# A change to a kernel

A Trainium2 kernel in raw Bass. Each change is traced through the code before it is run; then its result is given, and at the end why.

## The inputs

From the reference program:

~~~python
D_MODEL = 1024
BATCH = 1
SEQ = 256
DEPTH = 2
MIX_WIDTH = 1024
MIX_A = MIX_WIDTH // 2
MIX_B = MIX_WIDTH - MIX_A
MIX_C = MIX_WIDTH // 2
MIX_D = MIX_WIDTH - MIX_C
MLSTM_HEADS = 4
MLSTM_DH = MIX_A // MLSTM_HEADS
MLSTM_CHUNK = 64
LRU_HEADS = 4
LRU_DH = MIX_B // LRU_HEADS
LRU_CONV = 4
LRU_C = 8.0
S5_GROUP = 16
S5_GROUPS = MIX_C // S5_GROUP
S5_STATE = 64
GLA_HEADS = 4
GLA_DK = 64
GLA_DV = MIX_D // GLA_HEADS
GLA_GATE_RANK = 16
GLA_GATE_TEMP = 16.0
GLA_CHUNK = 64
N_EXPERTS = 64
TOP_K = 8
N_GROUPS = 8
TOPK_GROUPS = 4
D_EXPERT = 256
D_SHARED = 256
ROUTED_SCALE = 2.5
MOE_BLOCK = 128
N_EVEN = (DEPTH + 1) // 2
N_ODD = DEPTH // 2
ALPHA = (2.0 * DEPTH) ** 0.25
BETA = (8.0 * DEPTH) ** -0.25
EPS = 1e-5
F32 = jnp.float32
EVEN_SPLITS = [MIX_A, 2 * MIX_A, 3 * MIX_A, 4 * MIX_A, 4 * MIX_A + 2 * MLSTM_HEADS, 4 * MIX_A + 2 * MLSTM_HEADS + MIX_B]
EVEN_IN = 4 * MIX_A + 2 * MLSTM_HEADS + 2 * MIX_B
kernel_name = 'hybrid_mlstm_rglru_s5_gla_moe_deepnorm'
~~~

The reference program's inputs, by name, type and shape:

~~~text
x: float32 [1, 256, 1024]
ln1_w: float32 [2, 1024]
ln1_b: float32 [2, 1024]
ln2_w: float32 [2, 1024]
ln2_b: float32 [2, 1024]
w_out: float32 [2, 1024, 1024]
w_in_even: float32 [1, 1024, 3080]
mlstm_gate_b: float32 [1, 8]
mlstm_norm_w: float32 [1, 512]
lru_conv_w: float32 [1, 4, 512]
lru_conv_b: float32 [1, 512]
lru_wa: float32 [1, 4, 128, 128]
lru_ba: float32 [1, 512]
lru_wx: float32 [1, 4, 128, 128]
lru_bx: float32 [1, 512]
lru_lambda: float32 [1, 512]
w_in_odd: float32 [1, 1024, 2064]
s5_lam_re: float32 [1, 32, 64]
s5_lam_im: float32 [1, 32, 64]
s5_b_re: float32 [1, 32, 64, 16]
s5_b_im: float32 [1, 32, 64, 16]
s5_c_re: float32 [1, 32, 16, 64]
s5_c_im: float32 [1, 32, 16, 64]
s5_d: float32 [1, 512]
s5_log_dt: float32 [1, 32]
s5_glu_w: float32 [1, 512, 512]
s5_glu_b: float32 [1, 512]
gla_gate_w: float32 [1, 16, 256]
gla_gate_b: float32 [1, 256]
gla_norm_w: float32 [1, 512]
router_w: float32 [2, 1024, 64]
router_bias: float32 [2, 64]
exp_w_gate: float32 [2, 64, 1024, 256]
exp_w_up: float32 [2, 64, 1024, 256]
exp_w_down: float32 [2, 64, 256, 1024]
sh_w_gate: float32 [2, 1024, 256]
sh_w_up: float32 [2, 1024, 256]
sh_w_down: float32 [2, 256, 1024]
~~~

## The kernel

This version passes the check below. Parts that the changes do not touch are left out, as marked.

~~~python
import numpy as np
from contextlib import ExitStack
import concourse.bass as bass
from concourse import mybir
F32 = mybir.dt.float32
BF16 = mybir.dt.bfloat16
FR = mybir.dt.float32r
I32 = mybir.dt.int32
ALU = mybir.AluOpType
ACT = mybir.ActivationFunctionType
AX = mybir.AxisListType
P = 128
D = 1024
SEQ = 256
TT = SEQ // P
KC = D // P
NH = 4
DK = 64
LC = 64
NT = 16
NE = 64
NG = 8
TOPK = 8
TOPK_GROUPS = 4
DE = 256
JE = DE // P
CAP = 32
MAX_PASS = P // CAP
NSLOT = 4
OCT = 8
PAIRS = NE // 2
ALPHA = 4.0 ** 0.25
EPS = 1e-5
ROUTED_SCALE = 2.5
EW = KC * DE
BIG = 1e30
class Chain:
    def __init__(self, eng, sem):
        self.eng, self.sem, self.n = eng, sem, 0
    def link(self, ins):
        self.n += 1
        ins.then_inc(self.sem, 1)
        self.eng.wait_ge(self.sem, self.n)
class Banks:
    def __init__(self, tiles, full, done_a, done_d, jobs, fixed, turns=8, turn=0):
        self.tiles, self.full_sem, self.done = tiles, full, {"a": done_a, "d": done_d}
        self.jobs, last, count = {}, {}, {"a": 0, "d": 0}
        for i, (name, reader) in enumerate(jobs):
            b = fixed[name] if name in fixed else turn % turns
            turn += name not in fixed
            if reader:
                count[reader] += 1
            self.jobs[name] = (b, i + 1, reader, count.get(reader, 0), last.get(b))
            last[b] = name
    def tile(self, name):
        return self.tiles[self.jobs[name][0]]
    def full(self, name):
        return self.full_sem, self.jobs[name][1]
    def read(self, name):
        _, _, reader, n, _ = self.jobs[name]
        return self.done[reader], n
    def wait_free(self, pe, name):
        before = self.jobs[name][4]
        if before:
            pe.wait_ge(*self.read(before))
def build(nc, A, out, stages=("mix0", "moe0", "mix1", "moe1")):
    ctx = ExitStack()
    with ctx:
        def next_offset():
            return -(-nc.sbuf_base // 32) * 32
        def sb(name, shape, dt=F32):
            return ctx.enter_context(nc.sbuf_tensor(name, shape, dt))
        def sem(name):
            return ctx.enter_context(nc.semaphore(name))
        def sems(prefix, names):
            return {n: sem(f"{prefix}{n}") for n in names.split()}
        ew = sb("expert_weights", [P, NSLOT, 3 * EW])
# ... lines 78 to 96 left out
        bank = [ctx.enter_context(nc.psum_tensor(f"bank{i}", [P, 512], F32)) for i in range(8)]
# ... lines 98 to 158 left out
        S = sems("s_", "x_loaded x_loaded1 consts dve_chain act_chain pool_chain h_ready alpha_once out_stored "
                 "ln_stats ln_std")
        LN = [sems(f"ln{k}_", "params") for k in range(4)]
        MO = [sems(f"moe{l}_", "router_in tA tD hT_a hT_d rank_next sh_gu sh_silu sh_hidden halves halves_sb scores_psum scores "
# ... lines 163 to 173 left out
            MO[l]["second_part"] = sem(f"moe{l}_second_part")
            MO[l]["last_part"] = sem(f"moe{l}_last_part")
            MO[l]["gu_part"] = sem(f"moe{l}_gu_part")
        ring_in = [sem(f"ring_in{i}") for i in range(2)]
        ring = []
        def ring_add(name, parts):
            ring.append((name, parts))
# ... lines 181 to 206 left out
        def slot_of(name):
            return wring[:, ring_no[name] % 2, :]
# ... lines 209 to 212 left out
        def octet_tokens(l, v, c):
            if v == 0:
                flat = slot_of(f"sh_gu{l}")[:, c * 512:(c + 1) * 512]
            elif c < KC // 2:
                flat = hT[:, 2 * c:2 * c + 2, :].rearrange("p c s -> p (c s)")
            else:
                flat = octet_high[:, c - KC // 2, :]
            return flat.rearrange("p (e t s) -> p e t s", e=OCT, t=TT)
        def ring_free(name):
            l = int(name[-1])
            if name.startswith("sh"):
                return MO[l]["gu_full"], PAIRS - OCT // 2
            if name == LAST_OUT[l]:
                return (M0, M1)[l]["out_full"], 2 * TT
            return (B0, B1)[l].full(LAST_READER[name])
        LAST_OUT = ("out_a0", "out_b1")
        LAST_READER = {"xb0": "xb1", "k0": "k1", "q0": "q1", "v0": "v1", "gb0": "gb1", "o0": "o1", "out_b0": "out3",
                       "u1": "u1", "qk1": "qk1", "v1": "v1", "r1": "r1", "glu1": "gl1", "out_a1": "out3"}
        def ring_load(sp, n):
            if n >= 2:
                sp.wait_ge(*ring_free(ring[n - 2][0]))
            for off, c, w, src in ring[n][1]:
                sp.dma_start(wring[:, n % 2, off:off + c * w].rearrange("p (c w) -> p c w", w=w), src)\
                  .then_inc(ring_in[n % 2], 16)
        def ring_arrived(eng, name):
            n = ring_no[name]
            parts = sum(len(ring[m][1]) for m in range(n + 1) if m % 2 == n % 2)
            eng.wait_ge(ring_in[n % 2], 16 * parts)
        def ew_gu(s, c):
            return ew[:, s, 0:2 * EW].rearrange("p (w c f) -> p w c f", w=2, c=KC)[:, :, c, :]
        def ew_d(s):
            return ew[:, s, 2 * EW:3 * EW].rearrange("p (j n) -> p j n", j=JE)
        stage_no = {st: k for k, st in enumerate(stages)}
        block = ctx.enter_context(nc.Block())
        def wait_h(eng, st, t=TT - 1):
            k = stage_no[st]
            if k == 0:
                eng.wait_ge(S["x_loaded"], 32)
                eng.wait_ge(S["x_loaded1"], 16)
            else:
                eng.wait_ge(S["h_ready"], TT * (k - 1) + t + 1)
        def expert_load(sp, m, l, e, s):
            src_g = A["exp_w_gate"][l, e].rearrange("(p c) f -> p (c f)", c=KC)
            src_u = A["exp_w_up"][l, e].rearrange("(p c) f -> p (c f)", c=KC)
            sp.dma_start(ew[:, s, 0:EW], src_g).then_inc(m["gu_in"][s // 2], 16)
            sp.dma_start(ew[:, s, EW:2 * EW], src_u).then_inc(m["gu_in"][s // 2], 16)
        def expert_chunks(sp, l, e, s, chunks, landed):
            lo, hi = chunks[0] * DE, (chunks[-1] + 1) * DE
            src_g = A["exp_w_gate"][l, e].rearrange("(p c) f -> p (c f)", c=KC)
            src_u = A["exp_w_up"][l, e].rearrange("(p c) f -> p (c f)", c=KC)
            sp.dma_start(ew[:, s, lo:hi], src_g[:, lo:hi]).then_inc(landed, 16)
            sp.dma_start(ew[:, s, EW + lo:EW + hi], src_u[:, lo:hi]).then_inc(landed, 16)
        def down_half(sp, l, e, s, part, landed):
            src = A["exp_w_down"][l, e].rearrange("(p j) n -> p j n", j=JE)
            sp.dma_start(ew_d(s)[:, :, part * 512:(part + 1) * 512], src[:, :, part * 512:(part + 1) * 512])\
              .then_inc(landed, 16)
        def down_src(l, e):
            return A["exp_w_down"][l, e].rearrange("(p j) n -> p (j n)", j=JE)
        def sp_ln_params(sp, k, w, b):
            if k:
                sp.wait_ge(S["h_ready"], TT * k)
            sp.dma_start(lnw[:, :], w.partition_broadcast(P)).then_inc(LN[k]["params"], 16)
            sp.dma_start(lnb[:, :], b.partition_broadcast(P)).then_inc(LN[k]["params"], 16)
# ... lines 276 to 309 left out
        def sp_mix1(sp, npass):
            k = stage_no["mix1"]
            sp.wait_ge(MO[0]["y_parts"], npass * PAIRS)
            sp.dma_start(ws1[:, 6144:9216], A["s5_c"][:, 0:3072]).then_inc(M1["c_in"], 16)
            ring_load(sp, ring_no["u1"])
# ... lines 315 to 333 left out
        def first_load(sp, m, l, s):
            expert_load(sp, m, l, s, s)
            sp.dma_start(ew[:, s, 2 * EW:3 * EW], down_src(l, s)).then_inc(m["d_in"][s // 2], 16)
        LATE_SLOTS = ((2, 3), (3,))
        LN_INPUT = {"mix0": M0["out_full"], "mix1": M1["out_full"], "moe0": MO[0]["acc_full"], "moe1": MO[1]["acc_full"]}
        LAST_PARTS = ((0, 0, D), (1, 0, 512), (1, 512, D))
        def sp_moe(sp, l):
# ... lines 341 to 355 left out
            sp_ln_params(sp, k, A["ln2_w"][l], A["ln2_b"][l])
            def refill(base, it, u):
                sp.wait_ge(m["gu_full"], (base - 1) * 2 + u + 1)
                for s in (2 * u, 2 * u + 1):
                    expert_load(sp, m, l, it * NSLOT + s, s)
                sp.wait_ge(m["y_hi_full"], (base - 1) * 2 + u + 1)
                for s in (2 * u, 2 * u + 1):
                    sp.dma_start(ew[:, s, 2 * EW:3 * EW], down_src(l, it * NSLOT + s)).then_inc(m["d_in"][u], 16)
            def first_refill(ps):
                for part, (chunks, landed) in enumerate(((range(0, 2), m["gu_in"][0]), (range(2, 4), m["second_part"]))):
                    sp.wait_ge(m["gu_part"], 2 * ps + part + 1)
                    for s in range(2):
                        expert_chunks(sp, l, NSLOT + s, s, chunks, landed)
                sp.wait_ge(m["gu_full"], ps * PAIRS + 1)
                for s in range(2):
                    expert_chunks(sp, l, NSLOT + s, s, range(4, KC), m["last_part"])
                sp.wait_ge(m["y_hi_full"], ps * PAIRS + 1)
                for s in range(2):
                    sp.dma_start(ew[:, s, 2 * EW:3 * EW], down_src(l, NSLOT + s)).then_inc(m["d_in"][0], 16)
            def last_refill(ps):
                sp.wait_ge(m["gu_full"], ps * PAIRS + PAIRS - 2)
                for chunks, landed in ((range(0, 4), m["gu_in"][1]), (range(4, KC), m["second_part"])):
                    for s in (2, 3):
                        expert_chunks(sp, l, NE - NSLOT + s, s, chunks, landed)
                sp.wait_ge(m["y_hi_full"], ps * PAIRS + PAIRS - 2)
                for part, landed in enumerate((m["d_in"][1], m["last_part"])):
                    for s in (2, 3):
                        down_half(sp, l, NE - NSLOT + s, s, part, landed)
            def refills(ps):
                first_refill(ps)
                refill(ps * (NE // NSLOT) + 1, 1, 1)
                with sp.Fori(2, NE // NSLOT - 1) as it:
                    for u in range(2):
                        refill(ps * (NE // NSLOT) + it, it, u)
                refill(ps * (NE // NSLOT) + NE // NSLOT - 1, NE // NSLOT - 1, 0)
                last_refill(ps)
            refills(0)
            sp.wait_ge(m["npass"], 1)
            npass = sp.value_load(npass_i[0:1, 0:1], min_val=1, max_val=MAX_PASS)
            with sp.If(npass > 1):
                with sp.Fori(1, npass) as ps:
                    for u in range(2):
                        refill(ps * (NE // NSLOT), 0, u)
                    refills(ps)
            return npass
        def view(off, *shape, base=ws):
            n = int(np.prod(shape))
            v = base[:, off:off + n]
            if len(shape) == 2:
                v = v.rearrange("p (a b) -> p a b", a=shape[0])
            if len(shape) == 3:
                v = v.rearrange("p (a b c) -> p a b c", a=shape[0], b=shape[1])
            return v
        DH = 128
# ... lines 410 to 415 left out
        V = dict(views)
# ... lines 417 to 422 left out
        B0 = Banks(bank, M0["full"], M0["done_a"], M0["done_d"],
# ... lines 424 to 429 left out
                   {"out0": 0, "out1": 1, "out2": 2, "out3": 3, "yT0": 4, "yT1": 5, "G": 4, "gate_sum": 3}, turn=4)
        ws1 = ew[:, :, :].rearrange("p s n -> p (s n)")
        s5_room = ws1
        S5C = SEQ // 4
# ... lines 434 to 442 left out
        W = dict(views)
# ... lines 444 to 468 left out
        def _(sp):
# ... lines 470 to 472 left out
            for st in stages:
# ... lines 474 to 477 left out
                if st.startswith("moe"):
                    npass = sp_moe(sp, int(st[-1]))
            for i, (t, lo, hi) in enumerate(LAST_PARTS):
                sp.wait_ge(S["h_ready"], TT * (len(stages) - 1) + i + 1)
                sp.dma_start(out[0, t * P:(t + 1) * P, lo:hi], h[:, t, lo:hi]).then_inc(S["out_stored"], 16)
            sp.wait_ge(S["out_stored"], 16 * len(LAST_PARTS))
        N_CONSTS = 11
# ... lines 485 to 517 left out
        def pool_mix1(pool, chain):
# ... lines 519 to 525 left out
            for b in range(2):
                part = W["att"].rearrange("p h t s -> p (h t) s")[b * LC:(b + 1) * LC, :, b * LC:(b + 1) * LC]
                nc.gpsimd.affine_select(out=part, in_=part, compare_op=ALU.is_ge, fill=0.0, base=0,
                                        pattern=[[0, NH * TT], [1, LC]], channel_multiplier=-1)\
                         .then_inc(M1["masked"], 1)
                pool.wait_ge(M1["masked"], b + 1)
        def pool_moe(pool, l):
            m = MO[l]
            pool.wait_ge(S["h_ready"], TT * stage_no[f"moe{l}"])
            nc.gpsimd.tensor_copy(alpha_once, alpha[:, :]).then_inc(S["alpha_once"], 1)
            for t in range(TT):
                pool.wait_ge(m["top_parts"], t + 1)
                nc.gpsimd.tensor_tensor(h_low[l][:, t, :, :], h[:, t, :].rearrange("p (q c) -> p c q", c=KC),
                                        h_top[:, t, :, :], ALU.subtract).then_inc(m["low_part"], 1)
# ... lines 540 to 577 left out
        def warm_up(pe, b, count):
            for _ in range(count):
                nc.tensor.matmul(bank[b][:, 0:P], ident[:, :], ident[:, :], start=True, stop=True)
        def keep_clock(pe, b, count):
            for _ in range(count):
                nc.tensor.matmul(bank[b][:, 0:SEQ], ident[:, :], hT[:, 0, :], start=True, stop=True)
        def channel_half(pe, B, w, name, i, a):
            if a == 0:
                B.wait_free(pe, f"{name}{i}")
            for c in range(KC):
                last = nc.tensor.matmul(B.tile(f"{name}{i}")[:, a * SEQ:(a + 1) * SEQ],
                                        w[:, c, (2 * i + a) * P:(2 * i + a + 1) * P], hT[:, c, :],
                                        start=(c == 0), stop=(c == KC - 1))
            return last
        def channel_major(pe, B, w, name, i):
            channel_half(pe, B, w, name, i, 0)
            channel_half(pe, B, w, name, i, 1).then_inc(B.full_sem, 1)
        def token_major(pe, B, w, name, t):
            B.wait_free(pe, f"{name}{t}")
            for c in range(KC):
                last = nc.tensor.matmul(B.tile(f"{name}{t}")[:, :], hT[:, c, t * P:(t + 1) * P], w[:, c, :],
                                        start=(c == 0), stop=(c == KC - 1))
            last.then_inc(B.full_sem, 1)
        def ring_view(name, chunks=KC):
            return slot_of(name).rearrange("p (c n) -> p c n", c=chunks)
        def pe_direct(pe, qs):
            pe.wait_ge(M1["c_in"], 16)
            pe.wait_ge(M1["tables"], 1)
            for q in qs:
                for w in range(2):
                    for j in range(4):
                        out = bank[1][32 * j:32 * j + 32, q * 96:(q + 1) * 96].rearrange("p (k c) -> p k c", k=3)
                        last = nc.tensor.matmul(out, W["bbar"][:, w, 4 * j + q, :], W["cmat"][:, 0:3, w, 4 * j + q, :],
                                                start=(q == 0 and w == 0), stop=(w == 1), skip_group_check=True)
            if 3 in qs:
                last.then_inc(M1["direct"], 1)
        def turned_rows(i):
            return hT[:, 4 * (i % 2):4 * (i % 2) + 4, (i // 2) * P:(i // 2 + 1) * P]
        def u_rows(pe, t):
            for c in range(KC):
                nc.tensor.matmul(B1.tile("u0")[:, t * P:(t + 1) * P], ring_view("u1")[:, c, 0:P], hT[:, c, t * P:(t + 1) * P],
                                 start=(c == 0), stop=(c == KC - 1), skip_group_check=True)
        def low_part(pe, B, t):
            for c in range(KC):
                lo = 32 * (c % 4)
                last = nc.tensor.matmul(B.tile("low")[lo:lo + 32, t * P:(t + 1) * P], wgate[:, c, :],
                                        hT[:, c, t * P:(t + 1) * P], start=(c < 4), stop=(c >= 4), skip_group_check=True)
            return last
        def pe_transposes(pe, B, st):
            for t in range(TT):
# ... lines 628 to 637 left out
                for b in range(2):
                    for c in range(4):
                        last = nc.tensor.transpose(B.tile(f"T{2 * t + b}")[:, c * P:(c + 1) * P],
# ... lines 641 to 646 left out
            for b in range(4):
                pe.wait_ge(*B.read(f"T{b}"))
        def pe_out_first(pe, B, M, l, mixT, part):
            ring_arrived(pe, f"out_{part}{l}")
            w = ring_view(f"out_{part}{l}", 4)
            m0 = 4 * (part == "b")
            for t in range(TT):
                for n in range(2):
# ... lines 655 to 661 left out
                    last.then_inc(B.full_sem, 1)
        def pe_out_last(pe, B, M, l, mixT, part):
            ring_arrived(pe, f"out_{part}{l}")
            w = ring_view(f"out_{part}{l}", 4)
# ... lines 666 to 676 left out
        def pe_mix0(pe):
            B = B0
            quarters = wring[:, 0, :].rearrange("p (a c w) -> p a c w", a=4, c=KC)
            def first_part(i, a):
                for c in range(KC):
                    last = nc.tensor.matmul(B.tile(f"xb{i}")[:, a * SEQ:(a + 1) * SEQ], quarters[:, 2 * i + a, c, :],
                                            hT[:, c, :], start=(c == 0), stop=(c == KC - 1))
                return last
# ... lines 685 to 687 left out
            for c in range(KC):
                lo = 32 * (c % 4)
                last = nc.tensor.matmul(B.tile("gates")[lo:lo + 32, 0:SEQ], wgate[:, c, :], hT[:, c, :],
# ... lines 691 to 695 left out
            for g in range(2):
                last = nc.tensor.matmul(B.tile("gate_sum")[32 * g:32 * g + NH, 0:SEQ], fold8[:, g * NH:(g + 1) * NH],
# ... lines 698 to 703 left out
            nc.tensor.transpose(B.tile("G")[:, 0:P], hslot[:, 0:P], ident[:, :]).then_inc(B.full_sem, 1)
# ... lines 705 to 711 left out
            for i, row in enumerate((0, 5)):
                for t in range(TT):
                    last = nc.tensor.transpose(B.tile("cols")[:, (i * TT + t) * NH:(i * TT + t + 1) * NH],
# ... lines 715 to 718 left out
            for a in range(2):
                for i in range(2):
                    hd = 2 * i + a
                    group = slice(32 * i, 32 * i + NH)
                    last = nc.tensor.matmul(B.tile(f"bc{i}")[:, a * SEQ:(a + 1) * SEQ], sel[group, hd, :],
# ... lines 724 to 728 left out
            for name, w in (("r", wa_v), ("i", wx_v)):
                for i in range(2):
                    B.wait_free(pe, f"{name}{i}")
                    for a in range(2):
                        last = nc.tensor.matmul(B.tile(f"{name}{i}")[:, a * SEQ:(a + 1) * SEQ], w[:, 2 * i + a, :],
# ... lines 734 to 739 left out
            for hd in range(NH):
                B.wait_free(pe, f"S{hd}")
                nc.tensor.matmul(B.tile(f"S{hd}")[:, 0:SEQ], V["kT"][:, hd, 0:P], V["qT"][:, hd, :], start=True, stop=True)
                nc.tensor.matmul(B.tile(f"S{hd}")[:, SEQ:SEQ + P], V["kT"][:, hd, P:SEQ], V["qT"][:, hd, P:SEQ],
# ... lines 744 to 748 left out
            for hd in range(NH):
                B.wait_free(pe, f"N{hd}")
                pe.wait_ge(*B.read(f"S{hd}"))
                acc = B.tile(f"N{hd}")
# ... lines 753 to 762 left out
        def pe_mix1(pe):
            B = B1
# ... lines 765 to 767 left out
            def state_inputs(qs):
                for q in qs:
                    for w in range(2):
                        for r in range(4):
                            for j in range(4):
                                rows = slice(32 * j, 32 * j + 32)
                                last = nc.tensor.matmul(B.tile(f"bu{j}")[:, (2 * q + w) * S5C:(2 * q + w + 1) * S5C],
                                                        W["bt"][rows, 3 - r, w, q, :], phases[rows, q, r, :],
                                                        start=(r == 0), stop=(r == 3))
                                if (q, w, r) == (3, 1, 3):
                                    last.then_inc(B.full_sem, 1)
# ... lines 779 to 790 left out
            for a in range(2):
                last = nc.tensor.matmul(B.tile("ga")[:, a * SEQ:(a + 1) * SEQ], gate_w[:, a * P:(a + 1) * P],
# ... lines 793 to 804 left out
            for q in range(4):
                out = B.tile(f"y{q // 2}")[:, (q % 2) * SEQ:(q % 2 + 1) * SEQ].rearrange("p (r c) -> p r c", r=4)
# ... lines 807 to 810 left out
            for q in range(4):
# ... lines 812 to 814 left out
                out = B.tile(f"y{q // 2}")[:, (q % 2) * SEQ:(q % 2 + 1) * SEQ].rearrange("p (r c) -> p r c", r=4)
# ... lines 816 to 826 left out
            for pr in range(2):
                for t in range(TT):
                    last = nc.tensor.transpose(B.tile("keT")[:, (2 * pr + t) * P:(2 * pr + t + 1) * P],
                                               W["ke"][:, pr, t * P:(t + 1) * P], ident[:, :])
            last.then_inc(B.full_sem, 1)
            for hh in range(2):
                B.wait_free(pe, f"att{hh}")
                for pr in range(2):
                    for t in range(TT):
                        last = nc.tensor.matmul(B.tile(f"att{hh}")[:, (2 * pr + t) * P:(2 * pr + t + 1) * P],
# ... lines 837 to 842 left out
            for c in range(3):
                t, lo = c // 2, (c % 2) * LC
                B.wait_free(pe, f"U{c}")
                for hd in range(NH):
                    last = nc.tensor.matmul(B.tile(f"U{c}")[:, hd * P:(hd + 1) * P],
# ... lines 848 to 854 left out
            for i in range(2):
                B.wait_free(pe, f"gl{i}")
                for a in range(2):
                    for q in range(4):
                        last = nc.tensor.matmul(B.tile(f"gl{i}")[:, a * SEQ:(a + 1) * SEQ],
# ... lines 860 to 864 left out
            for t in range(TT):
                B.wait_free(pe, f"o{t}")
                for hd in range(NH):
                    nc.tensor.matmul(B.tile(f"o{t}")[:, hd * P:(hd + 1) * P], W["att"][:, hd, t, :],
                                     W["v"][:, t, hd * P:(hd + 1) * P], start=(hd == 0), stop=False, skip_group_check=True)
            for t in range(TT):
                for hd in range(NH):
                    for b in range(2):
                        c = 2 * t + b
                        if c > 0:
                            last = nc.tensor.matmul(B.tile(f"o{t}")[b * LC:(b + 1) * LC, hd * P:(hd + 1) * P],
# ... lines 876 to 882 left out
        def pe_head_transposes(pe, B):
            for i in range(2):
                B.wait_free(pe, f"yT{i}")
                for a in range(2):
                    for t in range(TT):
                        last = nc.tensor.transpose(B.tile(f"yT{i}")[:, a * SEQ + t * P:a * SEQ + (t + 1) * P],
                                                   hbuf[:, t, (2 * i + a) * P:(2 * i + a + 1) * P], ident[:, :])
                last.then_inc(B.full_sem, 1)
        def pe_turn_tile(pe, l, t):
            m = MO[l]
            wait_h(pe, f"moe{l}", t)
            for b in range(2):
                for c in range(4):
                    last = nc.tensor.transpose(bank[4 + 2 * t + b][:, c * P:(c + 1) * P],
                                               h[:, t, :].rearrange("p (q c) -> p c q", c=KC)[:, 4 * b + c, :],
                                               ident[:, :])
                last.then_inc(m["tD"] if t else m["tA"], 1)
        def pe_moe(pe, l):
            m = MO[l]
            ring_arrived(pe, f"sh_gu{l}")
            sh = slot_of(f"sh_gu{l}")[:, 0:2 * EW].rearrange("p (w c q j) -> p w c j q", w=2, c=KC, j=JE)
            def shared_up(w, j, lo, hi, chunks=range(KC)):
                for c in chunks:
                    dst = bank[4 + w][:, j * SEQ + lo:j * SEQ + hi]
                    last = nc.tensor.matmul(dst, sh[:, w, c, j, :], hT[:, c, lo:hi], start=(c == 0), stop=(c == KC - 1),
                                            skip_group_check=True)
                return last
# ... lines 910 to 924 left out
            def token_scores():
                pe.wait_ge(m["halves_sb"], 1)
                for t in range(TT):
                    last = nc.tensor.matmul(bank[7][:, t * NE:(t + 1) * NE], sg[:, t * P:(t + 1) * P], fold[:, :],
                                            start=True, stop=True)
                last.then_inc(m["scores_psum"], 1)
# ... lines 931 to 942 left out
            def slot_rows(t):
                return slice(t * 2 * CAP, (t + 1) * 2 * CAP)
            def scatter(par, halves=range(2)):
                for n in halves:
                    for part in (y_top, y_low):
                        for t in range(TT):
                            nc.tensor.matmul(bank[2 * t + n][:, :], onehotT[slot_rows(t), par, :],
                                             part[slot_rows(t), n * 512:(n + 1) * 512], start=False, stop=False,
                                             skip_group_check=True)
            def scatter_last(par):
                pe.wait_ge(m["y_parts"], npass * PAIRS + 1)
                for t in range(TT):
                    for n in range(2):
                        for part in (y_top, y_low):
                            last = nc.tensor.matmul(bank[2 * t + n][:, :], onehotT[slot_rows(t), par, :],
                                                    part[slot_rows(t), n * 512:(n + 1) * 512], start=False,
                                                    stop=(part is y_low), skip_group_check=True)
                        last.then_inc(m["acc_full"], 1)
            def add_alpha_h(t, n):
                nc.tensor.matmul(bank[2 * t + n][:, :], alpha_once, h[:, t, n * 512:(n + 1) * 512],
                                 start=False, stop=False, skip_group_check=True)
            def turn_gates(q, dst):
                nc.tensor.transpose(dst, gated[:, q, :, :, :].rearrange("p t a s -> p (t a s)"), ident[:, :])\
                  .then_inc(m["pt_full"], 1)
            def gather(c, b):
                for t in range(TT):
                    for part in (h_top, h_low[l]):
                        last = nc.tensor.matmul(bank[b][:, t * SEQ:(t + 1) * SEQ], part[:, t, c, :],
                                                onehot[:, t, :, :].rearrange("p e s -> p (e s)"),
                                                start=(part is h_top), stop=(part is h_low[l]))
                last.then_inc(m["gather_hi" if c % 2 else "gather_lo"], 1)
            def shared_down(j, t, n):
                nc.tensor.matmul(bank[2 * t + n][:, :], shid[:, j, t * P:(t + 1) * P], wd[:, j, n * 512:(n + 1) * 512],
                                 start=False, stop=False, skip_group_check=True)
# ... lines 977 to 989 left out
            def octets(ps, it, first=False, last=False):
                for v in range(2):
                    for q in range(OCT // 2):
                        u = q % 2
                        n = ps * PAIRS + it * OCT + v * (OCT // 2) + q
                        g = ps * (NE // NSLOT) + it * 4 + 2 * v + q // 2
                        opening = first and v == 0 and q == 0
                        ending = last and v == 1
                        if opening:
                            pe.wait_ge(m["pt_ready"], n + 2)
                        elif q == 0:
                            pe.wait_ge(m["xg_lo"], n + 4)
                            pe.wait_ge(m["xg_hi"], n + 4)
                        pe.wait_ge(m["gu_in"][u], 64 * g + 64)
                        for c in range(KC):
                            if opening:
                                pe.wait_ge(m["xg_hi" if c % 2 else "xg_lo"], n + c // 2 + 1)
                            if c == 2 and first and v == 0 and q == 2:
                                pe.wait_ge(m["second_part"], 128 * ps + 64)
                            if c == 4 and first and v == 0 and q == 2:
                                pe.wait_ge(m["last_part"], 96 * ps + 64)
                            if c == KC // 2 and ending and q == 3:
                                pe.wait_ge(m["second_part"], 128 * ps + 128)
                            for a in range(2):
                                last_mm = nc.tensor.matmul(
                                    bank[6][a * 2 * CAP:(a + 1) * 2 * CAP, :].rearrange("p (w f) -> p w f", w=2),
                                    octet_tokens(l, v, c)[:, 2 * q + a, :, :].rearrange("p t s -> p (t s)"),
                                    ew_gu(2 * u + a, c), start=(c == 0), stop=(c == KC - 1))
                            if opening and c in (1, 3):
                                last_mm.then_inc(m["gu_part"], 1)
                        last_mm.then_inc(m["gu_full"], 1)
                        pe.wait_ge(m["pt_ready"], n + 2)
                        pe.wait_ge(m["y_parts"], n + 1)
                        scatter(1 - u, (0,) if ending and q == 3 else (0, 1))
                        if not (ending and q == 3):
                            pe.wait_ge(m["gated"], n + 2)
                            turn_gates((q + 1) % 4, bank[7][:, 2 * P:3 * P])
# ... lines 1027 to 1031 left out
                        last_mm.then_inc(m["ht_full"], 1)
                        if ending and q == 3:
                            scatter(1 - u, (1,))
                        if not ending:
# ... lines 1036 to 1038 left out
                        k = v * (OCT // 2) + q
                        if first and k:
                            shared_down((k - 1) // 4, (k - 1) // 2 % 2, (k - 1) % 2)
                        if first and k == OCT - 1:
                            shared_down(1, 1, 1)
                        if last and v == 0:
                            add_alpha_h(q // 2, q % 2)
                        pe.wait_ge(m["ht_ready"], n + 1)
                        pe.wait_ge(m["d_in"][u], 32 * g + 32)
                        for half, b, free, full in ((0, 4, "xg_lo", "y_lo_full"), (1, 5, "xg_hi", "y_hi_full")):
                            if not ending:
                                pe.wait_ge(m[free], n + 5)
                            if ending and q == 3 and half:
                                pe.wait_ge(m["last_part"], 96 * ps + 96)
                            for j in range(JE):
                                for t in range(TT):
                                    for a in range(2):
# ... lines 1056 to 1062 left out
            with pe.Fori(0, npass) as ps:
                pe.wait_ge(m["y_parts"], ps * PAIRS + 1)
                pe.wait_ge(m["gated"], ps * PAIRS + 1)
                turn_gates(0, bank[6][:, 0:P])
                pe.wait_ge(m["sh_silu"], 1)
                for c in range(KC):
                    if c == 2:
                        pe.wait_ge(m["sh_hidden"], 1)
                    if c >= 3:
                        pe.wait_ge(m["xg_lo" if c % 2 else "xg_hi"], ps * PAIRS + (c - 3) // 2 + 1)
                    gather(c, opening_banks[c % 3])
                octets(ps, 0, first=True)
                with pe.Fori(1, NE // (2 * OCT) - 1) as it:
                    octets(ps, it)
# ... lines 1077 to 1079 left out
        def _(pe):
            pe.wait_ge(S["consts"], 1)
            warm_up(pe, 7, 14)
            pe.wait_ge(S["consts"], N_CONSTS)
            for st in stages:
                if st == "mix0":
                    pe_mix0(pe)
                if st == "mix1":
                    pe_mix1(pe)
                if st.startswith("moe"):
                    pe_moe(pe, int(st[-1]))
        def act_copies(act, B, name, dst):
            act.wait_ge(*B.full(name))
            nc.scalar.copy(dst, B.tile(name)[:, :].rearrange("p (a t) -> p a t", a=2)).then_inc(B.done["a"], 1)
        def act_turned(act, B, name):
            i = int(name[1])
            act.wait_ge(*B.full(name))
            nc.scalar.copy(turned_rows(i), B.tile(name)[:, :].rearrange("p (c t) -> p c t", c=4)).then_inc(B.done["a"], 1)
        def act_mix0(act, chain):
            B = B0
            act.wait_ge(*B.full("gates"))
            nc.scalar.copy(sg[:, :], B.tile("gates")[:, 0:SEQ]).then_inc(B.done["a"], 1)
# ... lines 1102 to 1110 left out
            nc.scalar.copy(hslot[:, P:2 * P], B.tile("G")[:, 0:P]).then_inc(B.done["a"], 1)
# ... lines 1112 to 1117 left out
            for name, dst, col in (("r", V["rg"], 20), ("i", V["ig"], 24)):
                for i in range(2):
                    act.wait_ge(*B.full(f"{name}{i}"))
                    for a in range(2):
                        last = nc.scalar.activation(dst[:, 2 * i + a, :], B.tile(f"{name}{i}")[:, a * SEQ:(a + 1) * SEQ],
                                                    ACT.Sigmoid, bias=cols0[:, col + 2 * i + a:col + 2 * i + a + 1])
                    last.then_inc(B.done["a"], 1)
            for t in range(TT):
                act.wait_ge(*B.full(f"v{t}"))
                nc.scalar.copy(V["v1"][:, t, :, 0:DH], B.tile(f"v{t}")[:, :].rearrange("p (h n) -> p h n", h=NH))\
# ... lines 1128 to 1134 left out
            for i in range(2):
                act.wait_ge(*B.full(f"gb{i}"))
                nc.scalar.activation(V["gg"][:, 2 * i:2 * i + 2, :], B.tile(f"gb{i}")[:, :].rearrange("p (a t) -> p a t", a=2),
# ... lines 1138 to 1140 left out
            for t in range(TT):
                act.wait_ge(*B.full(f"o{t}"))
                nc.scalar.activation(V["og"][:, t, :], B.tile(f"o{t}")[:, :], ACT.Sigmoid).then_inc(B.done["a"], 1)
            act_head_norm(act, M0)
            act_copies(act, B, "yT0", V["mixT"][:, 0:2, :])
        def act_s5_params(act):
            act.wait_ge(M1["cols"], 16)
            nc.scalar.activation(prm[:, 0, :], cols1[:, 32:48], ACT.Exp).then_inc(M1["dt"], 1)
            act.wait_ge(M1["ang"], 1)
            nc.scalar.activation(prm[:, 1, :], prm[:, 1, :], ACT.Exp)
            nc.scalar.activation(prm[:, 4, :], prm[:, 3, :], ACT.Sin, scale=0.5)
            nc.scalar.activation(prm[:, 5, :], prm[:, 3, :], ACT.Sin).then_inc(M1["sine"], 1)
        def act_direct(act):
            act.wait_ge(M1["zeros"], 1)
            act.wait_ge(M1["direct"], 2)
            for j in range(4):
                rows = slice(32 * j, 32 * j + 32)
                nc.scalar.copy(W["direct"][rows, :, :, 32 * j:32 * j + 32],
                               bank[1][rows, 0:384].rearrange("p (q k c) -> p q k c", q=4, k=3))
        def act_mix1(act, chain):
            B = B1
# ... lines 1162 to 1164 left out
            nc.scalar.copy(lowT[:, :], B.tile("low")[:, 0:SEQ]).then_inc(B.done["a"], 1)
            for i in range(2):
                act.wait_ge(*B.full(f"u{i}"))
                for a in range(2):
                    last = nc.scalar.copy(W["uT"][:, 2 * i + a, :].rearrange("p (r c) -> p r c", r=4),
                                          B.tile(f"u{i}")[:, a * SEQ:(a + 1) * SEQ].rearrange("p (c r) -> p r c", r=4))
# ... lines 1171 to 1179 left out
            for t in range(TT):
                act.wait_ge(*B.full(f"v{t}"))
                nc.scalar.copy(W["v"][:, t, :], B.tile(f"v{t}")[:, :]).then_inc(B.done["a"], 1)
            act.wait_ge(*B.full("r0"))
            nc.scalar.activation(W["og"][:, 0, :], B.tile("r0")[:, :], ACT.Silu).then_inc(B.done["a"], 1)
            act_copies(act, B, "keT", W["ke_tok"])
            act.wait_ge(M1["zeros"], 2)
            for hh in range(2):
                act.wait_ge(*B.full(f"att{hh}"))
                for b in range(2):
                    lo, hi = b * LC, (b + 1) * LC
                    src = B.tile(f"att{hh}")[lo:hi, :].rearrange("p (r t s) -> p r t s", r=2, t=TT)
# ... lines 1192 to 1197 left out
            nc.scalar.activation(W["og"][:, 1, :], B.tile("r1")[:, :], ACT.Silu).then_inc(B.done["a"], 1)
            for i in range(2):
                act.wait_ge(*B.full(f"gl{i}"))
                for a in range(2):
                    q = 2 * i + a
                    last = nc.scalar.activation(W["uT"][:, q, :], B.tile(f"gl{i}")[:, a * SEQ:(a + 1) * SEQ], ACT.Sigmoid,
# ... lines 1204 to 1208 left out
        def act_head_norm(act, M):
            act.wait_ge(S["consts"], N_CONSTS)
            act.wait_ge(M["hstat"], 1)
            nc.scalar.activation(hrs[:, :, :], hmv[:, :, :, 1], ACT.Sqrt, bias=epsc[:, 0:1]).then_inc(M["hstd"], 1)
        def act_rows(act, l, i):
            m = MO[l]
            act.wait_ge(m["tA"], 1 + i)
            nc.scalar.copy(turned_rows(i), bank[4 + i][:, :].rearrange("p (c t) -> p c t", c=4)).then_inc(m["hT_a"], 1)
        def act_top_part(l, t):
            nc.scalar.copy(h_top[:, t, :, :], h[:, t, :].rearrange("p (q c) -> p c q", c=KC))\
              .then_inc(MO[l]["top_parts"], 1)
        def act_first_tile(act, l):
            act_rows(act, l, 0)
            act_rows(act, l, 1)
            act_top_part(l, 0)
        def act_moe(act, l, chain):
# ... lines 1225 to 1236 left out
            def gathered(v, c, n, b):
                act.wait_ge(m["gather_lo"], n)
                nc.scalar.copy(octet_tokens(l, v, c).rearrange("p e t s -> p t e s"),
                               bank[b][:, :].rearrange("p (t e s) -> p t e s", t=TT, e=OCT)).then_inc(m["xg_lo"], 1)
            def octets(ps, it, last=False):
                for v in range(2):
                    for q in range(OCT // 2):
                        u = q % 2
                        n = ps * PAIRS + it * OCT + v * (OCT // 2) + q
                        act.wait_ge(m["gu_full"], n + 1)
                        nc.scalar.activation(sg[:, :], bank[6][:, 0:DE], ACT.Silu).then_inc(m["silu"], 1)
                        if not (last and v == 1):
                            gathered(1 - v, 2 * q, n + 5, 4)
                        act.wait_ge(m["y_hi_full"], n + 1)
                        nc.scalar.activation(y_top[:, 512:1024], bank[5][:, :], ACT.Copy, scale=slot_gate[:, u:u + 1])\
                          .then_inc(m["y_hi"], 1)
# ... lines 1253 to 1333 left out
        def dve_copies(dve, B, name, dst):
            dve.wait_ge(*B.full(name))
            nc.vector.tensor_copy(dst, B.tile(name)[:, :].rearrange("p (a t) -> p a t", a=2)).then_inc(B.done["d"], 1)
        def dve_turned(dve, B, name):
            i = int(name[1])
            dve.wait_ge(*B.full(name))
            nc.vector.tensor_copy(turned_rows(i), B.tile(name)[:, :].rearrange("p (c t) -> p c t", c=4))\
              .then_inc(B.done["d"], 1)
        def dve_mix0(dve, chain):
            B = B0
# ... lines 1344 to 1348 left out
            nc.vector.tensor_scalar(rows[:, 0, :], B.tile("gate_sum")[0:NH, 0:SEQ], cols0[0:NH, 32:33], None, ALU.add)
            nc.vector.tensor_scalar(rows[:, 1, :], B.tile("gate_sum")[32:32 + NH, 0:SEQ], cols0[32:32 + NH, 33:34], None, ALU.add)\
# ... lines 1351 to 1362 left out
            L = lamb
# ... lines 1364 to 1390 left out
            nc.vector.tensor_copy(gcol[:, :, :, :], B.tile("cols")[:, 0:16].rearrange("p (i t h) -> p i t h", i=2, t=TT))\
              .then_inc(B.done["d"], 1)
            dve.wait_ge(*B.read("cols"))
            for hd in range(NH):
# ... lines 1395 to 1397 left out
                nc.vector.scalar_tensor_tensor(out=argw[:, hd, 0:SEQ], in0=B.tile(name)[:, off:off + SEQ],
                                               scalar=gcol[:, 0, 0, hd:hd + 1], in1=maskc[:, :],
                                               op0=ALU.add, op1=ALU.min)
                last = nc.vector.scalar_tensor_tensor(out=argw[:, hd, SEQ:SEQ + P],
                                                      in0=B.tile(name)[:, off + P:off + SEQ],
# ... lines 1403 to 1411 left out
            for hd in range(NH):
                dve.wait_ge(*B.full(f"S{hd}"))
                dve.wait_ge(M0["expd"], hd + 1)
                nc.vector.scalar_tensor_tensor(out=argw[:, hd, :], in0=B.tile(f"S{hd}")[:, 0:SEQ + P],
# ... lines 1416 to 1432 left out
            for hd in range(NH):
                dve.wait_ge(*B.full(f"N{hd}"))
                acc = B.tile(f"N{hd}")
# ... lines 1436 to 1556 left out
        def dve_mix1(dve, chain):
            B = B1
# ... lines 1559 to 1562 left out
            for a in range(2):
                last = nc.vector.tensor_scalar(W["la"][:, a, :], B.tile("ga")[:, a * SEQ:(a + 1) * SEQ],
# ... lines 1565 to 1581 left out
            for j in range(4):
                bu = B.tile(f"bu{j}")[:, :].rearrange("p (q w c) -> p w q c", q=4, w=2)
# ... lines 1584 to 1601 left out
            k_ps = B.tile("qk1")[:, :].rearrange("p (a t) -> p a t", a=2)
            nc.vector.scalar_tensor_tensor(out=W["qd"], in0=B.tile("qk0")[:, :].rearrange("p (a t) -> p a t", a=2),
# ... lines 1604 to 1608 left out
            for q in range(4):
                last = nc.vector.scalar_tensor_tensor(out=W["gT"][:, q, :], in0=W["uT"][:, q, :], scalar=cols1[:, 48 + q:49 + q],
                                                      in1=B.tile(f"y{q // 2}")[:, (q % 2) * SEQ:(q % 2 + 1) * SEQ],
# ... lines 1612 to 1615 left out
            for c in range(3):
                dve.wait_ge(*B.full(f"U{c}"))
                for hd in range(NH):
                    lo = (hd % 2) * DK
                    new = W["state"][lo:lo + DK, c, hd, :]
                    add = B.tile(f"U{c}")[lo:lo + DK, hd * P:(hd + 1) * P]
# ... lines 1622 to 1636 left out
            for t in range(TT):
                dve.wait_ge(*B.full(f"o{t}"))
                nc.vector.tensor_copy(hbuf[:, t, :], B.tile(f"o{t}")[:, :]).then_inc(B.done["d"], 1)
# ... lines 1640 to 1672 left out
        def shared_hidden(dve, l):
            m = MO[l]
            dve.wait_ge(m["sh_silu"], 1)
            dve.wait_ge(m["sh_gu"], 2)
            nc.vector.tensor_tensor(shid[:, :, :], sh_silu[:, :, :], bank[5][:, :].rearrange("p (j t) -> p j t", j=JE),
                                    ALU.mult).then_inc(m["sh_hidden"], 1)
# ... lines 1679 to 1750 left out
            def select(e):
                nc.vector.tensor_tensor(onehot[:, :, :, :], slots,
                                        rank[:, :, bass.ds(e, OCT)].unsqueeze(3).broadcast_to([P, TT, OCT, CAP]),
                                        ALU.is_equal).then_inc(m["onehot"], 1)
            def weigh(q, e, selected):
                dve.wait_ge(m["onehot"], selected)
                nc.vector.tensor_tensor(gated[:, q, :, :, :], onehot[:, :, 2 * q:2 * q + 2, :],
                                        cw[:, :, bass.ds(e, 2)].unsqueeze(3).broadcast_to([P, TT, 2, CAP]),
                                        ALU.mult).then_inc(m["gated"], 1)
            def turned(par, n, src):
                dve.wait_ge(m["pt_full"], n)
                nc.vector.tensor_reduce(slot_gate[:, par:par + 1], src, AX.X, ALU.add)
                nc.vector.tensor_scalar(onehotT[:, par, :], src, 0.0, None, ALU.not_equal).then_inc(m["pt_ready"], 1)
            def gathered(v, c, n, b):
                dve.wait_ge(m["gather_hi"], n)
                nc.vector.tensor_copy(octet_tokens(l, v, c).rearrange("p e t s -> p t e s"),
                                      bank[b][:, :].rearrange("p (t e s) -> p t e s", t=TT, e=OCT))\
                  .then_inc(m["xg_hi"], 1)
            def next_pass(ps):
                nc.vector.tensor_scalar(rank[:, :, :], rank[:, :, :], float(CAP), None, ALU.subtract)\
                  .then_inc(m["rank_next"], 1)
                nc.vector.memset(shid[:, :, :], 0.0)
                nc.vector.memset(alpha_once, 0.0)
                dve.wait_ge(m["rank_next"], ps + 1)
                select(0)
                weigh(0, 0, (ps + 1) * (NE // OCT) + 1)
# ... lines 1777 to 1840 left out
_INS = ["x", "ln1_w", "ln1_b", "ln2_w", "ln2_b", "w_out", "w_in_even", "w_in_odd", "mlstm_norm_w", "gla_norm_w",
        "lru_wa", "lru_wx", "s5_glu_w", "gla_gate_w", "router_w", "router_bias",
        "exp_w_gate", "exp_w_up", "exp_w_down", "sh_w_gate", "sh_w_up", "sh_w_down"]
STAGES = ("mix0", "moe0", "mix1", "moe1")
def packed(inputs):
    def chans(a):
        a = np.asarray(a)
        return a.reshape(-1, P).T
# ... lines 1849 to 1864 left out
    def by_state(re, im):
        m = np.zeros((P, 2, NT, 32), np.float32)
        for w, a in enumerate((re, im)):
            a = a.reshape(NT, 2, 64, 16)
            for g in range(2):
                m[g * 64:(g + 1) * 64, w, :, g * 16:(g + 1) * 16] = a[:, g].transpose(1, 0, 2)
        return m[:, :, order]
# ... lines 1872 to 1884 left out
def kernel(**inputs):
# ... lines 1886 to 1891 left out
    for name, a in given.items():
        arrays[f"in_{name}"] = a
        A[name] = nc.dram_tensor(f"in_{name}", a.shape, mybir.dt.from_np(a.dtype), kind="ExternalInput").ap()
    for name, width in (("s5_rows", P), ("s5_b", 4096), ("s5_c", 6144)):
        A[name] = nc.dram_tensor(name, (P, width), F32, kind="Internal").ap()
    out = nc.dram_tensor("out_0", (1, SEQ, D), F32, kind="ExternalOutput").ap()
# ... lines 1898 to 1901 left out
~~~

## The check

Each version is built for the chip and then run in the instruction-level simulator with its race detector on. The run must end, and the outputs must be finite and agree with the reference within bounds. A version can fail by a data race, a semaphore race, a deadlock, NaN or inf, wrong values, a read of memory that it has not written, or a refusal by the build. The simulator fills memory that was never written with NaN and refuses most reads of bytes that still belong to an earlier tile.

## Change 1, to the kernel above

~~~diff
--- before.py
+++ after.py
@@ -361,17 +361,17 @@
                 sp.wait_ge(m["y_hi_full"], (base - 1) * 2 + u + 1)
                 for s in (2 * u, 2 * u + 1):
                     sp.dma_start(ew[:, s, 2 * EW:3 * EW], down_src(l, it * NSLOT + s)).then_inc(m["d_in"][u], 16)
-            def first_refill(ps):
-                for part, (chunks, landed) in enumerate(((range(0, 2), m["gu_in"][0]), (range(2, 4), m["second_part"]))):
-                    sp.wait_ge(m["gu_part"], 2 * ps + part + 1)
-                    for s in range(2):
-                        expert_chunks(sp, l, NSLOT + s, s, chunks, landed)
-                sp.wait_ge(m["gu_full"], ps * PAIRS + 1)
-                for s in range(2):
-                    expert_chunks(sp, l, NSLOT + s, s, range(4, KC), m["last_part"])
-                sp.wait_ge(m["y_hi_full"], ps * PAIRS + 1)
-                for s in range(2):
-                    sp.dma_start(ew[:, s, 2 * EW:3 * EW], down_src(l, NSLOT + s)).then_inc(m["d_in"][0], 16)
+            def early_refill(ps, pair):
+                u = pair % 2
+                sp.wait_ge(m["gu_part"], 2 * ps + u + 1)
+                for s in (2 * u, 2 * u + 1):
+                    expert_chunks(sp, l, NSLOT + s, s, range(0, 4), m["gu_in"][u])
+                sp.wait_ge(m["gu_full"], ps * PAIRS + u + 1)
+                for s in (2 * u, 2 * u + 1):
+                    expert_chunks(sp, l, NSLOT + s, s, range(4, KC), m["second_part"])
+                sp.wait_ge(m["y_hi_full"], ps * PAIRS + u + 1)
+                for s in (2 * u, 2 * u + 1):
+                    sp.dma_start(ew[:, s, 2 * EW:3 * EW], down_src(l, NSLOT + s)).then_inc(m["d_in"][u], 16)
             def last_refill(ps):
                 sp.wait_ge(m["gu_full"], ps * PAIRS + PAIRS - 2)
                 for chunks, landed in ((range(0, 4), m["gu_in"][1]), (range(4, KC), m["second_part"])):
@@ -382,8 +382,8 @@
                     for s in (2, 3):
                         down_half(sp, l, NE - NSLOT + s, s, part, landed)
             def refills(ps):
-                first_refill(ps)
-                refill(ps * (NE // NSLOT) + 1, 1, 1)
+                for pair in (2, 3):
+                    early_refill(ps, pair)
                 with sp.Fori(2, NE // NSLOT - 1) as it:
                     for u in range(2):
                         refill(ps * (NE // NSLOT) + it, it, u)
@@ -1004,18 +1004,16 @@
                         for c in range(KC):
                             if opening:
                                 pe.wait_ge(m["xg_hi" if c % 2 else "xg_lo"], n + c // 2 + 1)
-                            if c == 2 and first and v == 0 and q == 2:
-                                pe.wait_ge(m["second_part"], 128 * ps + 64)
-                            if c == 4 and first and v == 0 and q == 2:
-                                pe.wait_ge(m["last_part"], 96 * ps + 64)
+                            if c == KC // 2 and first and v == 0 and q >= 2:
+                                pe.wait_ge(m["second_part"], 192 * ps + 64 * (q - 1))
                             if c == KC // 2 and ending and q == 3:
-                                pe.wait_ge(m["second_part"], 128 * ps + 128)
+                                pe.wait_ge(m["second_part"], 192 * ps + 192)
                             for a in range(2):
                                 last_mm = nc.tensor.matmul(
                                     bank[6][a * 2 * CAP:(a + 1) * 2 * CAP, :].rearrange("p (w f) -> p w f", w=2),
                                     octet_tokens(l, v, c)[:, 2 * q + a, :, :].rearrange("p t s -> p (t s)"),
                                     ew_gu(2 * u + a, c), start=(c == 0), stop=(c == KC - 1))
-                            if opening and c in (1, 3):
+                            if first and v == 0 and q < 2 and c == KC // 2 - 1:
                                 last_mm.then_inc(m["gu_part"], 1)
                         last_mm.then_inc(m["gu_full"], 1)
                         pe.wait_ge(m["pt_ready"], n + 2)
@@ -1049,7 +1047,7 @@
                             if not ending:
                                 pe.wait_ge(m[free], n + 5)
                             if ending and q == 3 and half:
-                                pe.wait_ge(m["last_part"], 96 * ps + 96)
+                                pe.wait_ge(m["last_part"], 32 * ps + 32)
                             for j in range(JE):
                                 for t in range(TT):
                                     for a in range(2):
~~~

### Trace

1. The diff, hunk by hunk.
 - `first_refill` becomes `early_refill(ps, pair)`. It fills `ew` slots 2u and 2u+1: chunks 0 to 3 on `gu_in[u]`, chunks 4 to 7 on `second_part`, down weights on `d_in[u]`. `last_part` is no longer incremented here.
 - `refills` calls it for pairs 2 and 3, which replaces `refill(... + 1, 1, 1)`.
 - In `octets` on PE, the c == 2 wait and the `last_part` wait at c == 4 go. A `second_part` wait at c == 4 covers q = 2 and q = 3, and the ending threshold becomes 192 ps + 192.
 - `gu_part` is now incremented at c == 3 of q = 0 and q = 1, instead of c == 1 and c == 3 of q = 0.
 - The ending `last_part` wait becomes 32 ps + 32.
 - No buffer, bank, shape or operand is new.

2. Experts and slots. Pair 2 has u = 0, slots 0 and 1, and experts `NSLOT + s` = 4 and 5. Pair 3 has u = 1, slots 2 and 3, and experts 6 and 7. The removed `refill(..., 1, 1)` loaded `it * NSLOT + s` = 6 and 7 into slots 2 and 3. The column ranges are 0:1024 and 1024:2048 of each EW half, as `ew_gu` reads with KC = 8 and DE = 256. The coverage is complete.

3. Can the first-half refill overwrite weights still being read? `gu_part` value 1 in pass 0 comes from the c = 3, a = 1 matmul of q = 0. Value 2 comes from the same matmul of q = 1. The Trainium skill's PSUM page says MATMULs start and complete in program order, so the earlier reads of chunks 0 to 3 in both slots are finished. Chunks 4 to 7 wait for `gu_full` ≥ ps * 32 + u + 1, which the last matmul of that pair gives. The down weights wait for `y_hi_full` of that pair. All three overwrites are ordered. For ps = 1 the `gu_part` thresholds are 3 and 4, against two increments a pass, so they match.

4. Totals on `gu_in`. Each pair's first half is 2 slots × 2 DMAs × 16 = 64 on `gu_in[u]`. At q = 2 and q = 3, g = 16 ps + 1, so PE waits for 64 g + 64 = 128 in pass 0. That is 64 from the opening load and 64 from here. The opening loads are partly in left-out lines of `sp_moe`, but their share of the count is the one PE's unchanged q = 0 and q = 1 waits ask for. Pair 3's DMAs on `gu_in[1]` follow PE's q = 1 wait, because `gu_part` 2 comes after it. No mixing there.

5. Totals on `last_part`. Only `last_refill` increments it: two `down_half` calls at 16 = 32 a pass. PE waits for 32 ps + 32 at the ending. The values agree.

6. Totals on `second_part`. Pair 2 gives 64, pair 3 gives 64 and `last_refill` gives 64, so 192 a pass. PE waits for 192 ps + 64 at q = 2, 192 ps + 128 at q = 3 and 192 ps + 192 at the end. The totals agree and no wait is too high.

7. Could the new order on SP deadlock? SP needs `gu_part` 1, `gu_full` 1 and `y_hi_full` 1, all from n = 0. It then needs `gu_part` 2, `gu_full` 2 and `y_hi_full` 2, from n = 1. PE at q = 2 needs only pair 2's chunks, and SP issues those before it waits on anything from n = 1. At q = 3 PE needs pair 3's chunks, whose conditions are met by n = 1. The loop then starts at it = 2 with `gu_full` ≥ 3, from n = 2. There is no cycle.

8. The count on `second_part` is right in total; is each threshold tied to the right increments? Pair 2's upper half is four DMAs:
 `expert_chunks(sp, l, NSLOT + s, s, range(4, KC), m["second_part"])`.
 They are issued after `gu_full` ≥ 1. SP next waits `y_hi_full` ≥ 1, issues two down loads, waits `gu_part` ≥ 2, issues pair 3's first half, and waits `gu_full` ≥ 2. It then issues four more DMAs with the same `second_part`. Not one of these waits is on the landing of pair 2's upper half.

9. Is there an indirect tie through PE? `gu_full` 2 is the end of n = 1 (q = 1). PE's wait `second_part` ≥ 64 is at q = 2, c = 4, which is n = 2 and later in PE order. Before n = 1 ends, PE waits `gu_in[1]`, `pt_ready`, `y_parts` and others, none of which pair 2's upper DMAs increment. `y_hi_full` 1 belongs to n = 0. So SP may issue pair 3's upper half before PE has passed its wait for 64, with up to eight DMAs in flight on one semaphore. The total reachable is 128 while PE waits for 64.

10. Does DMA order rescue it? The Trainium skill's DMA page says that completion is not FIFO per issuing engine, that two DMAs in flight on one semaphore can pass a wait before the first has landed, and that each in-flight slot needs its own semaphore. Here the threshold 64 can be made of, say, 48 from pair 2 and 16 from pair 3. PE would then read chunks 4 to 7 of slot 0 or 1 while one is still arriving. The suspicion stands.

11. Comparison with the removed code. There the three pieces of pair 2 used `gu_in[0]`, `second_part` and `last_part`. The next increments of `second_part` came only from `last_refill` after `gu_full` ≥ ps * 32 + 30, long after PE's wait at n = 2. Pair 3 used `gu_in[1]` only. The gating by an already consumed wait existed there and is absent between pairs 2 and 3 now.

12. The other `second_part` waits. At q = 3 the threshold 128 needs every DMA of both pairs, and `last_refill` comes after `gu_full` 30, so it is unambiguous. The 192 threshold is the full sum too. In pass 1, pair 2's increments follow `gu_part` and `gu_full` of that pass, after PE's 192 wait. Only the 192 ps + 64 wait is ambiguous.

13. Weighing. Totals, slots and overwrite order are sound. The one fault is that PE's wait for 192 ps + 64 can be met by increments of pair 3. The missing order is structural, present on every schedule, and a race detector that follows semaphores should meet it as a semaphore race. The possible read of weights in flight is its consequence and ranks behind it. The forecast is a semaphore race on `second_part`.

Verdict before the run: it fails with a semaphore race (chance of passing: 6 in 100).

### Result

The version failed with a semaphore race.

~~~text
SemaphoreRace: PE (I-1529) waits for semaphore $243 moe0_second_part >= 64, which can be met by SP (I-129) (incremented it to 16), SP (I-130) (incremented it to 32), SP (I-131) (incremented it to 48), SP (I-132) (incremented it to 64) and also by SP (I-142) (incremented it to 80), SP (I-143) (incremented it to 96), SP (I-144) (incremented it to 112), SP (I-145) (incremented it to 128): on hardware the wait may pass after either.
~~~

## Trying a fix

Step 9 found this. I-1529 is PE's wait for 64, I-129 to I-132 are pair 2's upper DMAs, and I-142 to I-145 are pair 3's. Pair 3 needs a separate counter; `last_part` is idle until `last_refill`, so another SP wait is unnecessary.

~~~diff
--- before.py
+++ after.py
@@ -369,5 +369,5 @@
                 sp.wait_ge(m["gu_full"], ps * PAIRS + u + 1)
                 for s in (2 * u, 2 * u + 1):
-                    expert_chunks(sp, l, NSLOT + s, s, range(4, KC), m["second_part"])
+                    expert_chunks(sp, l, NSLOT + s, s, range(4, KC), m["last_part" if u else "second_part"])
                 sp.wait_ge(m["y_hi_full"], ps * PAIRS + u + 1)
                 for s in (2 * u, 2 * u + 1):
@@ -1005,8 +1005,10 @@
                             if opening:
                                 pe.wait_ge(m["xg_hi" if c % 2 else "xg_lo"], n + c // 2 + 1)
-                            if c == KC // 2 and first and v == 0 and q >= 2:
-                                pe.wait_ge(m["second_part"], 192 * ps + 64 * (q - 1))
+                            if c == KC // 2 and first and v == 0 and q == 2:
+                                pe.wait_ge(m["second_part"], 128 * ps + 64)
+                            if c == KC // 2 and first and v == 0 and q == 3:
+                                pe.wait_ge(m["last_part"], 96 * ps + 64)
                             if c == KC // 2 and ending and q == 3:
-                                pe.wait_ge(m["second_part"], 192 * ps + 192)
+                                pe.wait_ge(m["second_part"], 128 * ps + 128)
                             for a in range(2):
                                 last_mm = nc.tensor.matmul(
@@ -1048,5 +1050,5 @@
                                 pe.wait_ge(m[free], n + 5)
                             if ending and q == 3 and half:
-                                pe.wait_ge(m["last_part"], 32 * ps + 32)
+                                pe.wait_ge(m["last_part"], 96 * ps + 96)
                             for j in range(JE):
                                 for t in range(TT):
~~~

Each upper half now has its own counter. `second_part` gains 64 from pair 2 and 64 from `last_refill`, 128 a pass; `last_part` gains 64 from pair 3 and 32 from `last_refill`, 96 a pass. `last_refill` waits for `gu_full` of pair 30, after both PE waits. The new risk is a threshold that disagrees with these totals, or another race hidden behind the first; the recount makes both unlikely. Chance of passing: 93 in 100.

The patched version passed the check.

The run confirms that separate counters and the new thresholds pass together; no hunk was tested alone, and the patched version was not run on a chip. The patch cures the fault. It adds no SP wait and gives up no overlap that the change made. The forecast's "`gu_full` of pair 30" is off by one: the threshold `ps * PAIRS + PAIRS - 2` is 30 in pass 0, reached when the last gate and up matmul of n = 29 completes.

## Why change 1 failed

An increment that a wait on DMAs did not count is safe only when it is ordered after the wait or after the increments that the wait counted. The message names pair 3's four increments, which are ordered after neither, and the Trainium skill's page on DMA describes the same hazard for two DMAs in flight on one semaphore. Before the change, pair 3's upper half stayed on `gu_in[1]`, so PE's partial wait had only one group to count. A chip could meet the fault too: PE could read chunks 4 to 7 of slot 0 or 1 before they land.

The trace in hindsight. Steps 8 to 10 decided it, and they hold. Step 4 leaned on left-out opening loads, and the message does not touch `gu_in`. The result settles that the indirect path through `gu_full` and `y_hi_full` gives no protection. The pass of the patched version fits step 13, which named this wait as the one fault.

To carry over. When a change puts a second group of DMAs on a semaphore that already carries one, check that the second group's increments are ordered after the wait for the first group's partial count, or after the first group's increments that this wait counts; matching totals do not show it.
